# A change to a kernel

A Trainium2 kernel in raw Bass. Each change is traced through the code before it is run; then its result is given, and at the end why.

## The inputs

From the reference program:

~~~python
D_MODEL = 1024
BATCH = 1
SEQ = 256
DEPTH = 2
N_EVEN = (DEPTH + 1) // 2
N_ODD = DEPTH // 2
A_QK_DIM = 64
A_V_DIM = 2 * A_QK_DIM
A_WIDTH = D_MODEL // 2
A_HEADS = A_WIDTH // A_V_DIM
ROPE_DIM = A_QK_DIM // 4
ROPE_THETA = 500000.0
Q_BLOCK = 128
B_WIDTH = D_MODEL // 2
B_HEADS = 8
B_HEAD_DIM = B_WIDTH // B_HEADS
CONV_WIDTH = 4
LRU_C = 8.0
IN_WIDTH = 3 * A_WIDTH + 2 * B_WIDTH
POOL_WINDOWS = (2, 4, 8, 16)
POOL_GROUPS = len(POOL_WINDOWS)
POOL_GROUP_DIM = D_MODEL // POOL_GROUPS
FFN_DIM = 2816
N_EXPERTS = 8
TOP_K = 2
EXPERT_DIM = 3584
NORM_EPS = 1e-6
SUBLN_EPS = 1e-5
DEPTH_2 = 1
GRID_W = 64
CTX_LEN = 256
CHUNK = 64
F_TINY = 1e-30
DN_HEADS = 4
DN_DK = 128
DN_DV = 128
DN_QK = DN_HEADS * DN_DK
DN_V = DN_HEADS * DN_DV
CONV_K = 3
HG_HEADS = 4
HG_DK = 128
HG_DV = 128
HG_K = HG_HEADS * HG_DK
HG_V = HG_HEADS * HG_DV
N_GROUPS = 4
EXPERTS_PER_GROUP = 8
N_EXPERTS_2 = N_GROUPS * EXPERTS_PER_GROUP
TOP_K_IN_GROUP = 2
D_EXPERT = D_MODEL // 2
MOE_BLOCK = 128
def setup_inputs(seed=0):
    out = dict(first_inputs(seed))
    for name, value in second_inputs(seed + 1).items():
        if name != "x":
            out[name + "_2"] = value
    return out
def setup_inputs(seed=0):
    import zlib
    import numpy as np
    out = dict(_drawn_inputs(seed))
    spreads = {}
    factors = {'rg_ba': 8.0,
     'rg_bx': 8.0,
     'ctx_2': 4.888,
     'c_ctx_2': 8.0,
     'b_ada_2': 3.017,
     'g_mix_2': 8.0,
     'g_ffn_2': 5.401,
     'g_final_2': 7.408,
     'dn_norm_g_2': 8.0,
     'hg_norm_g_2': 8.0,
     'b_router_grp_2': 8.0,
     'b_router_exp_2': 35.772}
    for name, (base, spread) in spreads.items():
        noise = np.random.default_rng([zlib.crc32(name.encode()), seed]).standard_normal(out[name].shape)
        drawn = base * np.exp(spread * noise) if base else spread * noise
        out[name] = jnp.asarray(drawn.astype(out[name].dtype))
    for name, factor in factors.items():
        out[name] = (out[name] * factor).astype(out[name].dtype)
    return out
~~~

## The kernel

This version passes the check below. Parts that the changes do not touch are left out, as marked.

~~~python
import math
from contextlib import ExitStack
import numpy as np
import concourse.bass as bass
from concourse import mybir
F32 = mybir.dt.float32
ALU = mybir.AluOpType
ACT = mybir.ActivationFunctionType
AX = mybir.AxisListType
P = 128
D = 1024
KC = D // P
S = 256
NT = S // P
# ... lines 15 to 18 left out
E1, F1 = 8, 3584
E2, F2 = 32, 512
UW = 512
C1, C2 = 96, 64
NSLOT = 6
SLOT = 4096
# ... lines 25 to 27 left out
C_ID, C_ONE, C_LE, C_GE, C_IOTA = 0, 128, 256, 384, 512
# ... lines 29 to 37 left out
    at, out = 0, {}
# ... lines 39 to 100 left out
        for half in (0, 8):
# ... lines 102 to 105 left out
    s_, t_ = np.arange(S)[:, None], np.arange(S)[None, :]
# ... lines 107 to 110 left out
def build(nc, ins, out):
    ctx = ExitStack()
    with ctx:
        sems, count = {}, {}
        def sem(name):
            if name not in sems:
                sems[name] = ctx.enter_context(nc.semaphore(name))
            return sems[name]
# ... lines 119 to 128 left out
        def inc(name):
            if name not in shared:
                return sem(name)
            k = emitted[name] = emitted.get(name, 0) + 1
            group, value = place[name, k]
            emitted[group] = emitted.get(group, 0) + 1
            assert emitted[group] == value, (name, k)
            return sem(group)
        def at(name, value):
            if name not in shared:
                return sem(name), value
            group, total = place[name, value]
            return sem(group), total
        def sb(name, shape):
            return ctx.enter_context(nc.sbuf_tensor(name, shape, F32))
        ring = sb("ring", [P, NSLOT, SLOT])
        res = sb("res", [P, NT, D])
# ... lines 146 to 155 left out
        ps = ctx.enter_context(nc.psum_tensor("ps", [P, 8, 512], F32))
        def area(off, *dims):
            n = int(np.prod(dims))
            assert off + n <= NAR, (off, dims)
            v = arena[:, off:off + n]
            if len(dims) == 2:
# ... lines 162 to 167 stand in the diff
            n = int(np.prod(dims))
# ... lines 169 to 172 left out
            if len(dims) == 2:
                v = v.rearrange("p (a b) -> p a b", a=dims[0])
# ... lines 175 to 180 stand in the diff
                v = ps[:, b, 0:dims[0] * dims[1]].rearrange("p (a b) -> p a b", a=dims[0])
            return v
        ident = table[:, C_ID:C_ID + P]
        ones = table[:, C_ONE:C_ONE + P]
        tri_le = table[:, C_LE:C_LE + P]
        tri_ge = table[:, C_GE:C_GE + P]
        iota = table[:, C_IOTA:C_IOTA + P]
# ... lines 188 to 196 left out
        def over(ap, n):
            shape = list(ap.shape)
            return ap[..., None].to_broadcast(shape + [n])
# ... lines 200 to 229 left out
        brow = area(4096, D)
# ... lines 231 to 238 stand in the diff
        GcT = area(5632, 2, NT, P)
        ysb = area(6144, D)
# ... lines 241 to 250 left out
        mx1, mx2, dm, e2_, g1_, g2_ = sm(NT), sm(NT), sm(NT), sm(NT), sm(NT), sm(NT)
        i1_ = sm(NT)
        lgt = area(9216, NT, E2)
# ... lines 254 to 256 left out
        seli = area(9536, NT, E2)
        rank = area(9600, NT, E2 + 2)
        comb = area(9700, NT, E2 + 2)
        cmax, rnd, rndt = sm(1), sm(1), sm(1)
        rounds_i = [ctx.enter_context(nc.sbuf_tensor("rounds%d" % i, [P, 1], mybir.dt.int32)) for i in range(2)]
# ... lines 262 to 270 left out
        gsum, gmx, gprob = sm(NT), sm(NT), sm(NT)
# ... lines 272 to 284 left out
        WK = [[area(8192 + 4608 * d + 512 * i, H, P) for i in range(9)] for d in range(2)]
# ... lines 286 to 317 left out
        glrow = area(10240, D)
        wre = area(11264, KC, 36)
# ... lines 320 to 339 stand in the diff
                w = w[0]
# ... lines 341 to 350 left out
        FU = [(u * UW, min(UW, FFN - u * UW)) for u in range(-(-FFN // UW))]
# ... lines 352 to 357 left out
        plan += [("poolw", ins["pool_w"][0].rearrange("g (k p) n -> p (g k) n", p=P), 8, S, ("pool_y", 1))]
# ... lines 359 to 365 stand in the diff
        READ = {"k": ("k_proj", 4), "v": ("v2_proj", 4), "q": ("q_proj", 1), "zd": ("zd_proj", 1), "hq": ("hq_proj", 1),
# ... lines 367 to 369 left out
        plan2 += [("brd", *rows("w_br_dn_2", 0, 4), ("br", 4)), ("brh", *rows("w_br_hg_2", 0, 4), ("br", 8))]
# ... lines 371 to 381 stand in the diff
        def p1_count(s_, d, l):
# ... lines 383 to 393 left out
        def _(sp):
            def load(i, before):
                _, src, k, n, _ = entry(i)
                if before:
                    sp.wait_ge(*at(before[0], before[1]))
                if src is None:
# ... lines 400 to 447 stand in the diff
                            sp.wait_ge(*at("m2_u", need))
                        if part == 2 and need is not None:
                            sp.wait_ge(*at("m2_dn", need))
                        for j in range(2):
# ... lines 452 to 454 left out
                            dst = ring[:, s_, :].rearrange("p (k n) -> p k n", k=KC if part < 2 else 4)
# ... lines 456 to 460 left out
            def overflow_pairs():
                sp.wait_ge(*at("rounds2_ready", 1))
                rounds = sp.value_load(rounds_i[1][0:1, 0:1], min_val=1, max_val=8)
                with sp.If(rounds > 1):
                    sp.wait_ge(*at("m2_dn", PAIRS))
                    with sp.Fori(1, rounds) as r:
                        stream_pairs("x", r * PAIRS, [None] * NSLOT)
                        sp.wait_ge(*at("m2_dn", r * PAIRS + PAIRS))
                        sp.sem_inc(sem("rounds_streamed"), 1)
            before = [None] * NSLOT
            for i in range(len(plan)):
                if i == 1:
                    sp.wait_ge(*at("rows_in", 16 * (len(ROWS_A) + len(ROWS_B))))
                    sp.wait_ge(*at("x_in", 16))
# ... lines 475 to 487 stand in the diff
            stream_pairs("m", 0, before)
            overflow_pairs()
            sp.wait_ge(*at("result", 1))
            sp.dma_start(out[0].rearrange("(t p) d -> p t d", p=P), res[:, :, :]).then_inc(inc("out_stored"), 16)
            sp.wait_ge(*at("out_stored", 16))
        @block.tensor
        def _(pe):
            mm = nc.tensor.matmul
            def take(name):
                i = number[name]
                _, src, k, n, _ = entry(i)
                pe.wait_ge(*at("loaded%d" % (i % NSLOT), 16 * (i // NSLOT + 1)))
                return slot(i, k, n)
            def chain(outp, pairs):
                n = len(pairs)
                for i, (l, r) in enumerate(pairs):
                    last = mm(outp, l, r, start=(i == 0), stop=(i == n - 1))
                return last
# ... lines 506 to 533 left out
            def mlp_up(g, u, j, n, T, hsrc):
                if n >= 4:
                    pe.wait_ge(*at("act_ready", n - 3))
                chain(ps[:, n % 4, 0:T], [(g[:, k, j * P:(j + 1) * P], hsrc[:, k, :]) for k in range(KC)])
# ... lines 538 to 626 stand in the diff
                def gather(g, b):
                    pe.wait_ge(*at("m2_G", R * G_ + g + 1))
                    if not isinstance(g, int):
                        pe.wait_ge(*at("m2_added", (R * G_ + g) * 2 - 1))
                    elif x == "x":
                        pe.wait_ge(*at("m2_added", (R * G_ + g) * 2))
                    for k in range(KC):
                        chain(ps[:, 2 + k // 4, (k % 4) * P:(k % 4 + 1) * P],
                              [(xnA[:, t, k * P:(k + 1) * P], m_G[:, t, :]) for t in range(NT)])
                    for t in range(NT):
                        last = nc.tensor.transpose(ps[:, 7, t * P:(t + 1) * P], m_Gc[:, t, :], ident)
                    last.then_inc(inc("m2_gath"), 1)
                def scatter(k, b):
                    pe.wait_ge(*at("m2_y", R * PAIRS + k + 1))
                    pe.wait_ge(*at("m2_gcT", R * G_ + k + 1))
                    for t in range(NT):
                        for c in range(2):
                            last = mm(ps[:, (6 if t == 0 else 4) + c, :], GcT[:, 1 - b, t, :], ysb[:, c * 512:(c + 1) * 512],
                                      start=True, stop=True)
                        last.then_inc(inc("m2_scat"), 1)
                def pair(p, b):
                    x_ = xgT[:, b, :].rearrange("p (k c) -> p k c", k=KC)
# ... lines 649 to 678 left out
            def routed_pairs():
                pe.wait_ge(*at("sel2_ready", 1))
                E = E2
                mm(ps[:, 7, 0:E], tri_le, seli[:, 0, 0:E], start=True, stop=True)
                chain(ps[:, 7, E:2 * E], [(ones, seli[:, 0, 0:E]), (tri_le, seli[:, 1, 0:E])])
                chain(ps[:, 7, 2 * E:3 * E], [(ones, seli[:, 0, 0:E]), (ones, seli[:, 1, 0:E])]).then_inc(inc("rank2_sum"), 1)
                pe.wait_ge(*at("rounds2_ready", 1))
                pe.sem_inc(sem("m2_y"), 1)
                pairs_round("m", 0)
                rounds = pe.value_load(rounds_i[1][0:1, 0:1], min_val=1, max_val=8)
# ... lines 689 to 708 stand in the diff
            nc.tensor.transpose(ps[:, 7, 128:128 + NB], rowsB[0:NB, :], ident[0:NB, 0:NB]).then_inc(inc("colsT_ready"), 1)
# ... lines 710 to 797 left out
            for n in range(len(chunks) + 1):
# ... lines 799 to 803 left out
                if n >= 1:
                    u, j = chunks[n - 1]
                    d_ = take("fd%d" % u)
# ... lines 807 to 829 left out
            pe.wait_ge(*at("router1_in", 16))
# ... lines 831 to 837 stand in the diff
                chain(ps[:, 4 + m, S:2 * S], [(w[:, k, m * P:(m + 1) * P], hT[:, k, S:2 * S]) for k in range(KC)])
# ... lines 839 to 1101 left out
        def _(ve):
            V = nc.vector
            def done(ins_, name="ve_step"):
                count[name] = count.get(name, 0) + 1
                ins_.then_inc(inc(name), 1)
                ve.wait_ge(*at(name, count[name]))
# ... lines 1108 to 1128 left out
            def top(E, lg_, m, oh):
                done(V.tensor_reduce(m, lg_, AX.X, ALU.max))
                done(V.tensor_tensor(oh, lg_, over(m, E), ALU.is_equal))
# ... lines 1132 to 1147 stand in the diff
                    done(V.tensor_tensor(g1_, g1_, scale, ALU.mult))
                done(V.tensor_tensor(g2_, e2_, g1_, ALU.mult))
                done(V.tensor_tensor(o1, o1, over(g1_, E), ALU.mult))
                done(V.tensor_tensor(o2, o2, over(g2_, E), ALU.mult))
# ... lines 1152 to 1158 stand in the diff
                    done(V.tensor_scalar(rndt, cmax, float(k * C), None, ALU.is_gt))
                    done(V.tensor_tensor(rnd, rnd, rndt, ALU.add))
# ... lines 1161 to 1225 stand in the diff
                def select(g):
# ... lines 1227 to 1235 left out
                def add(k):
                    for t in range(NT):
                        ve.wait_ge(*at("m2_scat", (R * G_ + k) * 2 + t + 1))
                        a_ = facc[:, t, :].rearrange("p (c n) -> p c n", c=2)
                        o = 6 if t == 0 else 4
                        V.tensor_tensor(a_, a_, ps[:, o:o + 2, :], ALU.add).then_inc(inc("m2_added"), 1)
# ... lines 1242 to 1408 left out
            norm(4)
# ... lines 1410 to 1423 stand in the diff
            for t in range(NT):
# ... lines 1425 to 1477 left out
            for s_ in range(4):
# ... lines 1479 to 1510 left out
                for l in range(1, len(LEVELS)):
                    for d in range(2):
                        T, U = WK[d][4], WK[d][5]
# ... lines 1514 to 1653 left out
            for t in range(NT):
# ... lines 1655 to 1661 stand in the diff
                for b in range(2):
# ... lines 1663 to 1676 left out
        def _(ac):
            def act(*a, **k):
                return nc.scalar.activation(*a, **k)
            def done(ins_, name="ac_step"):
                count[name] = count.get(name, 0) + 1
                ins_.then_inc(inc(name), 1)
                ac.wait_ge(*at(name, count[name]))
            def norm(i, src=res, need=None):
# ... lines 1685 to 1688 left out
                done(last, "sumsq")
# ... lines 1690 to 1733 stand in the diff
                    ac.wait_ge(*at("m2_gath", R * G_ + g + 1))
                    act(GcT[:, b, :, :], ps[:, 7, 0:NT * P].rearrange("p (t q) -> p t q", t=NT), ACT.Copy).then_inc(inc("m2_gcT"), 1)
# ... lines 1736 to 1747 left out
            def routed_pairs():
                pairs_round("m", 0)
                rounds = ac.value_load(rounds_i[1][0:1, 0:1], min_val=1, max_val=8)
# ... lines 1751 to 1811 left out
            for n in range(FFN // P):
# ... lines 1813 to 1815 left out
                act(sgb[:, n % 4, :], ps[:, n % 4, 0:256], ACT.Silu).then_inc(inc("sg_ready"), 1)
            norm(2)
            ac.wait_ge(*at("ctx_in", 16))
# ... lines 1819 to 1826 stand in the diff
            done(act(kc, kc, ACT.Silu))
# ... lines 1828 to 1933 left out
            done(act(frow.rearrange("p (a b) -> p a b", a=2), ps[:, 4:6, :], ACT.Copy), "frow_ready")
# ... lines 1935 to 1941 stand in the diff
        def _(po):
            G = nc.gpsimd
            po.dma_start(res[:, :, :], ins["x"][0].rearrange("(t p) d -> p t d", p=P)).then_inc(inc("x_in"), 16)
            po.dma_start(table[:, :], ins["k_table"]).then_inc(inc("table_in"), 16)
            po.dma_start(const1, ins["k_table1"]).then_inc(inc("table1_in"), 16)
# ... lines 1947 to 2022 left out
    arrays, ins = {}, {}
# ... lines 2024 to 2028 left out
        ins[name] = nc.dram_tensor("in_" + name, a.shape, mybir.dt.from_np(a.dtype), kind="ExternalInput").ap()
# ... lines 2030 to 2033 left out
~~~

## The check

Each version is built for the chip and then run in the instruction-level simulator with its race detector on. The run must end, and the outputs must be finite and agree with the reference within bounds. A version can fail by a data race, a semaphore race, a deadlock, NaN or inf, wrong values, a read of memory that it has not written, or a refusal by the build. The simulator fills memory that was never written with NaN and refuses most reads of bytes that still belong to an earlier tile.

## Change 1, to the kernel above

~~~diff
--- before.py
+++ after.py
@@ -162,6 +162,8 @@
                 return v.rearrange("p (a b) -> p a b", a=dims[0])
             if len(dims) == 3:
                 return v.rearrange("p (a b c) -> p a b c", a=dims[0], b=dims[1])
+            if len(dims) == 4:
+                return v.rearrange("p (a b c d) -> p a b c d", a=dims[0], b=dims[1], c=dims[2])
             return v
         taken = [0]
         def sm(*dims):
@@ -175,6 +177,7 @@
             if len(dims) == 3:
                 v = v.rearrange("p (a b c) -> p a b c", a=dims[0], b=dims[1])
             return v
+        flat = ps[:, :, :].rearrange("p b n -> p (b n)")
         def bank(b, *dims):
             v = ps[:, b, :]
             if len(dims) == 2:
@@ -231,8 +234,11 @@
         poolT = area(5120, KC, S)
         rw1 = area(17000, KC, E1)
         xnA = xn
-        m_act = area(12288, 8, P)
-        m_sg = area(2048, 8, P)
+        un_sg = area(2048, 3, P)
+        un_actT = area(12288, 4, 3, 32)
+        un_act = area(12672, 3, P)
+        un_Gc = area(13056, NT, 3, 4, 32)
+        un_GcT = area(13824, 2, NT * 3, P)
         xgT = area(3072, 2, KC * P)
         m_G = area(5120, NT, P)
         m_Gc = area(5376, NT, P)
@@ -320,20 +326,6 @@
         brt = area(11600, 36)
         lg36 = area(11700, NT, 36)
         epsc = sm(1)
-        class Moe:
-            def __init__(self, n, experts, per, U, C, wg, wu, wd, load0):
-                self.n, self.experts, self.per, self.U, self.C, self.load0 = n, experts, per, U, C, load0
-                self.wg, self.wu, self.wd = wg, wu, wd
-                self.E = experts // per
-                self.W = per * C
-                self.chunks = 4 * self.E * U
-            def own(self, c):
-                o = self.C * (c // 4 if self.per > 1 else 0)
-                return slice(o, o + self.C)
-        def moe_sources(moe, e, j):
-            return (moe.wg[e, :, j * UW:(j + 1) * UW].rearrange("(k p) n -> p k n", p=P),
-                    moe.wu[e, :, j * UW:(j + 1) * UW].rearrange("(k p) n -> p k n", p=P),
-                    moe.wd[e, j * UW:(j + 1) * UW, :].rearrange("(k p) n -> p k n", p=P))
         def cols(name, c0, n=512, k=KC):
             w = ins[name]
             if len(w.shape) == 3:
@@ -359,7 +351,8 @@
         while len(plan) % NSLOT:
             plan.append(("pad%d" % len(plan), None, 0, 0, ("down_done", 1)))
         M1 = len(plan)
-        moe1 = Moe(1, E1, 1, F1 // UW, C1, ins["moe_wg"][0], ins["moe_wu"][0], ins["moe_wd"][0], M1)
+        U1 = F1 // UW
+        UNITS = E1 * U1
         number = {e[0]: i for i, e in enumerate(plan)}
         COL = {"k": 512, "v": 1024, "q": 0, "zd": 1536, "hq": 2064, "f0": 2576, "hi": 3600, "f1": 3088, "hz": 4112,
                "gd0": 4624, "gd1": 5136, "gh0": 5648, "gh1": 6160}
@@ -371,11 +364,10 @@
         plan2 += [("wo%d" % i, *cols("w_out_2", 512 * i), ("y2_ready", i + 1)) for i in range(2)]
         while len(plan2) % NSLOT:
             plan2.append(("padb%d" % len(plan2), None, 0, 0, ("y2_ready", 1)))
-        P2 = M1 + 3 * moe1.E * moe1.U
+        P2 = M1 + 3 * UNITS
         M2 = P2 + len(plan2)
         number.update({e[0]: P2 + i for i, e in enumerate(plan2)})
         PAIRS = E2 // 2
-        moe2 = Moe(2, E2, 2, 1, C2, ins["w_exp_gate_2"][0], ins["w_exp_up_2"][0], ins["w_exp_down_2"][0], M2)
         def entry(i):
             return plan[i] if i < M1 else plan2[i - P2]
         TILE = ((2, 3, 0, 1), (3, 2, 1, 0))
@@ -400,48 +392,39 @@
                     sp.sem_inc(sem("loaded%d" % (i % NSLOT)), 16)
                 else:
                     sp.dma_start(slot(i, k, n), src).then_inc(inc("loaded%d" % (i % NSLOT)), 16)
-            def load_unit(moe, x, e, j, par, gu, dn):
-                for t, src in enumerate(moe_sources(moe, e, j)):
-                    need = (gu, gu, dn)[t]
-                    if isinstance(need, tuple):
-                        sp.wait_ge(*at(need[0], need[1]))
-                    elif need is not None:
-                        sp.wait_ge(*at("m%d_%s" % (moe.n, "dn" if t == 2 else "gu"), need))
-                    s_ = 3 * par + t
-                    dst = ring[:, s_, :].rearrange("p (k n) -> p k n", k=KC if t < 2 else 4)
-                    sp.dma_start(dst, src).then_inc(inc("%sloaded%d" % ("" if x == "m" else "x%d_" % moe.n, s_)), 16)
-            def stream(moe, x, R, first):
-                per = 2 * moe.U
-                def unit(p, w):
-                    v = p * per + w
-                    e, j = 2 * p + w // moe.U, w % moe.U
-                    load_unit(moe, x, e, j, w % 2, R + 4 * v - 4, R + 4 * v)
-                for w in range(per):
-                    if w < 2:
-                        for t, src in enumerate(moe_sources(moe, w // moe.U, w % moe.U)):
-                            s_ = 3 * w + t
+            def stream_units(x, R, first):
+                def load(e, w, j, up, down):
+                    for t, (name, k) in enumerate((("moe_wg", KC), ("moe_wu", KC), ("moe_wd", 4))):
+                        s_ = 3 * (w % 2) + t
+                        if up is None:
                             if first[s_]:
                                 sp.wait_ge(*at(first[s_][0], first[s_][1]))
-                            dst = ring[:, s_, :].rearrange("p (k n) -> p k n", k=KC if t < 2 else 4)
-                            sp.dma_start(dst, src).then_inc(inc("%sloaded%d" % ("" if x == "m" else "x%d_" % moe.n, s_)), 16)
-                    else:
-                        unit(0, w)
-                with sp.Fori(1, moe.E // 2) as p:
-                    for w in range(per):
-                        unit(p, w)
-            def overflow(moe):
-                sp.wait_ge(*at("rounds%d_ready" % moe.n, 1))
-                N = moe.chunks
-                rounds = sp.value_load(rounds_i[moe.n - 1][0:1, 0:1], min_val=1, max_val=8)
+                        elif t < 2:
+                            sp.wait_ge(*at("m1_up", up))
+                        else:
+                            sp.wait_ge(*at("m1_dn", down))
+                        src = ins[name][0][e, :, j * UW:(j + 1) * UW] if t < 2 else ins[name][0][e, j * UW:(j + 1) * UW, :]
+                        sp.dma_start(ring[:, s_, :].rearrange("p (k n) -> p k n", k=k), src.rearrange("(k p) n -> p k n", p=P))\
+                            .then_inc(inc("%sloaded%d" % ("" if x == "m" else "x1_", s_)), 16)
+                for w in range(2 * U1):
+                    n = R * UNITS + w - 1
+                    load(w // U1, w, w % U1, n if w >= 2 else None, n)
+                with sp.Fori(1, E1 // 2) as p:
+                    for w in range(2 * U1):
+                        n = R * UNITS + 2 * U1 * p + w - 1
+                        load(2 * p + w // U1, w, w % U1, n, n)
+            def overflow_units():
+                sp.wait_ge(*at("rounds1_ready", 1))
+                rounds = sp.value_load(rounds_i[0][0:1, 0:1], min_val=1, max_val=8)
                 with sp.If(rounds > 1):
-                    sp.wait_ge(*at("m%d_dn" % moe.n, N + 4))
+                    sp.wait_ge(*at("m1_dn", UNITS))
                     with sp.Fori(1, rounds) as r:
-                        stream(moe, "x", r * N, [None] * NSLOT)
-                        sp.wait_ge(*at("m%d_dn" % moe.n, r * N + N + 4))
+                        stream_units("x", r, [None] * NSLOT)
+                        sp.wait_ge(*at("m1_dn", r * UNITS + UNITS))
                         sp.sem_inc(sem("rounds_streamed"), 1)
             def stream_pairs(x, R, first):
                 def load_pair(p, need):
-                    for part, w in enumerate((moe2.wg, moe2.wu, moe2.wd)):
+                    for part, w in enumerate([ins[n][0] for n in ("w_exp_gate_2", "w_exp_up_2", "w_exp_down_2")]):
                         if part == 0 and need is not None:
                             sp.wait_ge(*at("m2_g", need))
                         if part == 1 and need is not None:
@@ -475,13 +458,9 @@
                     sp.wait_ge(*at("table_in", 16))
                 load(i, before[i % NSLOT])
                 before[i % NSLOT] = plan[i][4]
-            stream(moe1, "m", 0, before)
-            overflow(moe1)
-            def tail_of(moe):
-                n = moe.chunks
-                g_, d_ = "m%d_gu" % moe.n, "m%d_dn" % moe.n
-                return [(g_, n - 4), (g_, n - 4), (d_, n), (g_, n), (g_, n), (d_, n + 4)]
-            before = tail_of(moe1)
+            stream_units("m", 0, before)
+            overflow_units()
+            before = [("m1_up", UNITS - 1), ("m1_up", UNITS - 1), ("m1_dn", UNITS - 1), ("m1_up", UNITS), ("m1_up", UNITS), ("m1_dn", UNITS)]
             for i in range(P2, M2):
                 load(i, before[i % NSLOT])
                 before[i % NSLOT] = entry(i)[4]
@@ -538,89 +517,84 @@
                 last = chain(ps[:, n % 4, 256:256 + T], [(u[:, k, j * P:(j + 1) * P], hsrc[:, k, :]) for k in range(KC)])
                 last.then_inc(inc("gu_ready"), 1)
                 return last
-            def moe_round(moe, x, R):
-                C, U, E = moe.W, moe.U, moe.E
-                N = moe.chunks
-                nm = "m%d_" % moe.n
-                ld = "" if x == "m" else "x%d_" % moe.n
-                ld0 = moe.load0 // NSLOT if x == "m" else (R - 1) * (E * U // 2)
+            def units_round(x, R):
+                ld = "" if x == "m" else "x1_"
+                ld0 = M1 // NSLOT if x == "m" else (R - 1) * (UNITS // 2)
+                G_ = E1 + 1
                 def gather(g, b):
-                    pe.wait_ge(*at(nm + "G", R * (E + 1) + g + 1))
-                    pe.wait_ge(*at(nm + "added", R * (E + 1) + g))
+                    pe.wait_ge(*at("m1_G", R * G_ + g + 1))
+                    if isinstance(g, int) and x == "x":
+                        pe.wait_ge(*at("m1_added", (R * G_ + g) * 2))
                     for k in range(KC):
-                        chain(ps[:, 2 + k // 4, (k % 4) * C:(k % 4 + 1) * C],
-                              [(xnA[:, t, k * P:(k + 1) * P], m_G[:, t, 0:C]) for t in range(NT)])
+                        chain(ps[:, 5 + k // 4, (k % 4) * C1:(k % 4 + 1) * C1],
+                              [(xnA[:, t, k * P:(k + 1) * P], m_G[:, t, 0:C1]) for t in range(NT)])
                     for t in range(NT):
-                        last = nc.tensor.transpose(ps[0:C, 6, t * P:(t + 1) * P], m_Gc[:, t, 0:C], ident)
-                    last.then_inc(inc(nm + "gath"), 1)
+                        for r in range(3):
+                            i = 3 * t + r
+                            to = ps[:, 7, i * P:(i + 1) * P] if i < 4 else ps[:, 1 + i, 4 * C1:512]
+                            last = nc.tensor.transpose(to, un_Gc[:, t, r, :, :].rearrange("p q s -> p (q s)"), ident)
+                    last.then_inc(inc("m1_gath"), 1)
                 def scatter(k, b):
-                    pe.wait_ge(*at(nm + "y", R * E + k + 1))
-                    pe.wait_ge(*at(nm + "gcT", R * (E + 1) + k + 1))
-                    pe.wait_ge(*at(nm + "xg", R * (E + 1) + k + 1))
+                    pe.wait_ge(*at("m1_y", R * E1 + k + 1))
+                    pe.wait_ge(*at("m1_gcT", R * G_ + k + 1))
                     for t in range(NT):
-                        for c in range(2):
-                            last = mm(ps[:, (6 if t == 0 else 2) + c, :], GcT[0:C, 1 - b, t, :], ysb[0:C, c * 512:(c + 1) * 512],
-                                      start=True, stop=True)
-                        last.then_inc(inc(nm + "scat"), 1)
-                def expert(e, b, v, half):
-                    par0 = (b * U) % 2
-                    n0 = R * N + 4 * v
-                    x_ = xgT[:, b, 0:KC * C].rearrange("p (k c) -> p k c", k=KC)
-                    pe.wait_ge(*at(nm + "xg", R * (E + 1) + e + 1))
-                    def where(c, q):
-                        j = c // 4
-                        return (par0 + j) % 2, half + q + (par0 + j) // 2
-                    def up(c, q=0):
-                        par, hf = where(c, q)
-                        if c % 4 == 0:
-                            for s_ in (3 * par, 3 * par + 1):
-                                pe.wait_ge(*at("%sloaded%d" % (ld, s_), (ld0 + hf) * 16 + 16))
-                        pe.wait_ge(*at(nm + "act", n0 + 8 * q + c + 3))
-                        for half_, s_ in ((0, 3 * par), (1, 3 * par + 1)):
-                            w = ring[:, s_, :].rearrange("p (k n) -> p k n", k=KC)
-                            last = chain(ps[:, c % 2, 256 * half_:256 * half_ + C],
-                                         [(w[:, k, (c % 4) * P:(c % 4 + 1) * P], x_[:, k, :]) for k in range(KC)])
-                        last.then_inc(inc(nm + "gu"), 1)
-                    def down(c, q=0):
-                        par, hf = where(c, q)
-                        if c % 4 == 0:
-                            pe.wait_ge(*at("%sloaded%d" % (ld, 3 * par + 2), (ld0 + hf) * 16 + 16))
-                        pe.wait_ge(*at(nm + "act", n0 + 8 * q + c + 5))
-                        w = ring[:, 3 * par + 2, :].rearrange("p (k n) -> p k n", k=4)
-                        for h_ in range(2):
-                            last = mm(ps[0:C, 4 + h_, :], m_act[:, c % (4 * moe.per), 0:C], w[:, c % 4, h_ * 512:(h_ + 1) * 512],
-                                      start=(c == 0), stop=(c == 4 * U - 1))
-                        last.then_inc(inc(nm + "dn"), 1)
+                        for r in range(3):
+                            for q in range(4):
+                                last = mm(ps[:, 4 + q, t * S:(t + 1) * S], un_GcT[32 * q:32 * q + 32, 1 - b, 3 * t + r, :],
+                                          ysb[32 * q:32 * q + 32, r * S:(r + 1) * S], start=(r == 0), stop=(r == 2))
+                    last.then_inc(inc("m1_scat"), 1)
+                def expert(e, b, n0, h0):
+                    x_ = xgT[:, b, 0:KC * C1].rearrange("p (k c) -> p k c", k=KC)
+                    def up(j):
+                        w = b * U1 + j
+                        par = w % 2
+                        for s_ in (3 * par, 3 * par + 1):
+                            pe.wait_ge(*at("%sloaded%d" % (ld, s_), (ld0 + h0 + w // 2) * 16 + 16))
+                        gu = ring[:, 3 * par:3 * par + 2, :].rearrange("p m (k n) -> p m k n", k=KC)
+                        for r in range(3):
+                            for k in range(KC):
+                                for q in range(4):
+                                    last = mm(flat[32 * q:32 * q + 32, S * r:S * r + S], x_[:, k, 32 * r:32 * r + 32],
+                                              gu[:, :, k, q * P:(q + 1) * P], start=(k == 0), stop=(k == KC - 1))
+                        last.then_inc(inc("m1_up"), 1)
+                    def turn(j):
+                        pe.wait_ge(*at("m1_act", n0 + j + 1))
+                        for r in range(3):
+                            last = nc.tensor.transpose(ps[:, 2, r * P:(r + 1) * P], un_act[:, r, :], ident)
+                        last.then_inc(inc("m1_T"), 1)
+                    def down(j):
+                        w = b * U1 + j
+                        s_ = 3 * (w % 2) + 2
+                        pe.wait_ge(*at("%sloaded%d" % (ld, s_), (ld0 + h0 + w // 2) * 16 + 16))
+                        pe.wait_ge(*at("m1_aT", n0 + j + 1))
+                        if j == 0:
+                            pe.wait_ge(*at("m1_added", (R * G_ + e) * 2 + 2))
+                        d_ = ring[:, s_, :].rearrange("p (k n) -> p k n", k=4)
+                        for c in range(4):
+                            for r in range(3):
+                                for q in range(4):
+                                    last = mm(flat[32 * q:32 * q + 32, 3 * 512 + S * r:3 * 512 + S * r + S], un_actT[:, c, r, :],
+                                              d_[:, c, q * S:(q + 1) * S], start=(j == 0 and c == 0 and r != 1),
+                                              stop=(j == U1 - 1 and c == 3), skip_group_check=True)
+                        last.then_inc(inc("m1_dn"), 1)
+                    pe.wait_ge(*at("m1_xg", R * G_ + e + 1))
                     up(0)
                     scatter(e, b)
-                    if U == 2:
-                        for c in range(7):
-                            if c == 6:
-                                gather(e + 1, 1 - b)
-                            up(c + 1)
-                            down(c)
-                    else:
-                        for c in range(4):
-                            up(c + 1)
-                            down(c)
-                        with pe.Fori(0, (U - 3) // 2) as q:
-                            for c in range(4, 12):
-                                up(c + 1, q)
-                                down(c, q)
-                        for c in range(4 * U - 8, 4 * U - 1):
-                            if c == 4 * U - 2:
-                                gather(e + 1, 1 - b)
-                            up(c + 1)
-                            down(c)
-                    down(4 * U - 1)
+                    turn(0)
+                    for j in range(1, U1):
+                        up(j)
+                        down(j - 1)
+                        turn(j)
+                    gather(e + 1, 1 - b)
+                    down(U1 - 1)
                 gather(0, 0)
-                with pe.Fori(0, E // 2) as p:
+                with pe.Fori(0, E1 // 2) as p:
                     for b in range(2):
-                        expert(2 * p + b, b, 2 * U * p + U * b, U * p + (b * U) // 2)
-                scatter(E, 0)
+                        expert(2 * p + b, b, R * UNITS + 2 * U1 * p + U1 * b, U1 * p)
+                scatter(E1, 0)
             def pairs_round(x, R):
                 ld = "" if x == "m" else "x2_"
-                ld0 = moe2.load0 // NSLOT if x == "m" else (R - 1) * PAIRS
+                ld0 = M2 // NSLOT if x == "m" else (R - 1) * PAIRS
                 G_ = PAIRS + 1
                 def weights(s_, k):
                     return ring[:, s_, :].rearrange("p (k n) -> p k n", k=k)
@@ -689,20 +663,19 @@
                 with pe.If(rounds > 1):
                     with pe.Fori(1, rounds) as r:
                         pairs_round("x", r)
-            def routed(moe):
-                pe.wait_ge(*at("sel%d_ready" % moe.n, 1))
-                E = moe.experts
+            def routed_units():
+                pe.wait_ge(*at("sel1_ready", 1))
+                E = E1
                 mm(ps[:, 7, 0:E], tri_le, seli[:, 0, 0:E], start=True, stop=True)
                 chain(ps[:, 7, E:2 * E], [(ones, seli[:, 0, 0:E]), (tri_le, seli[:, 1, 0:E])])
-                chain(ps[:, 7, 2 * E:3 * E], [(ones, seli[:, 0, 0:E]), (ones, seli[:, 1, 0:E])]).then_inc(inc("rank%d_sum" % moe.n), 1)
-                pe.wait_ge(*at("rounds%d_ready" % moe.n, 1))
-                pe.sem_inc(sem("m%d_dn" % moe.n), 4)
-                pe.sem_inc(sem("m%d_y" % moe.n), 1)
-                moe_round(moe, "m", 0)
-                rounds = pe.value_load(rounds_i[moe.n - 1][0:1, 0:1], min_val=1, max_val=8)
+                chain(ps[:, 7, 2 * E:3 * E], [(ones, seli[:, 0, 0:E]), (ones, seli[:, 1, 0:E])]).then_inc(inc("rank1_sum"), 1)
+                pe.wait_ge(*at("rounds1_ready", 1))
+                pe.sem_inc(sem("m1_y"), 1)
+                units_round("m", 0)
+                rounds = pe.value_load(rounds_i[0][0:1, 0:1], min_val=1, max_val=8)
                 with pe.If(rounds > 1):
                     with pe.Fori(1, rounds) as r:
-                        moe_round(moe, "x", r)
+                        units_round("x", r)
             pe.wait_ge(*at("table_in", 16))
             pe.wait_ge(*at("rows_in", 16 * (len(ROWS_A) + len(ROWS_B))))
             nc.tensor.transpose(ps[:, 7, 0:NA], rowsA[0:NA, :], ident[0:NA, 0:NA])
@@ -831,7 +804,7 @@
             for t in range(NT):
                 last = chain(ps[:, 6, t * E1:(t + 1) * E1], [(hTx[:, k, t * P:(t + 1) * P], rw1[:, k, :]) for k in range(KC)])
             last.then_inc(inc("logits_ready"), 1)
-            routed(moe1)
+            routed_units()
             w = take("k")
             pe.wait_ge(*at("res_ready", 4))
             for m in range(4):
@@ -1132,16 +1105,15 @@
                 done(V.scalar_tensor_tensor(oh, oh, -64.0, iota[:, None, 0:E].to_broadcast([P, NT, E]), ALU.mult, ALU.add))
                 done(V.tensor_reduce(i1_, oh, AX.X, ALU.min))
                 done(V.tensor_tensor(oh, oh, over(i1_, E), ALU.is_equal))
-            def route(moe, lg_, scale):
-                E, C = moe.experts, moe.C
+            def route(i, E, C, lg_, scale):
                 o1, o2, s_ = oh1[:, :, 0:E], oh2[:, :, 0:E], seli[:, :, 0:E]
                 top(E, lg_, mx1, o1)
                 l2 = lgm[:, :, 0:E]
                 done(V.scalar_tensor_tensor(l2, o1, -BIG, lg_, ALU.mult, ALU.add))
                 top(E, l2, mx2, o2)
-                done(V.tensor_tensor(s_, o1, o2, ALU.add), "sel%d_ready" % moe.n)
-                done(V.tensor_tensor(dm, mx2, mx1, ALU.subtract), "top%d_diff" % moe.n)
-                ve.wait_ge(*at("top%d_exp" % moe.n, 1))
+                done(V.tensor_tensor(s_, o1, o2, ALU.add), "sel%d_ready" % i)
+                done(V.tensor_tensor(dm, mx2, mx1, ALU.subtract), "top%d_diff" % i)
+                ve.wait_ge(*at("top%d_exp" % i, 1))
                 done(V.tensor_scalar(g1_, e2_, 1.0, None, ALU.add))
                 done(V.reciprocal(g1_, g1_))
                 if scale is not None:
@@ -1152,7 +1124,7 @@
                 V.memset(comb[:, :, E:E + 2], 0.0)
                 V.memset(rank[:, :, E:E + 2], -1.0)
                 done(V.tensor_tensor(comb[:, :, 0:E], o1, o2, ALU.add))
-                ve.wait_ge(*at("rank%d_sum" % moe.n, 1))
+                ve.wait_ge(*at("rank%d_sum" % i, 1))
                 done(V.tensor_reduce(cmax, ps[:, 7, 2 * E:3 * E], AX.X, ALU.max))
                 done(V.tensor_scalar(rnd, cmax, float(C), 1.0, ALU.is_gt, ALU.add))
                 for k in range(2, -(-S // C)):
@@ -1161,65 +1133,51 @@
                 done(V.tensor_tensor(rank[:, :, 0:E], ps[:, 7, 0:2 * E].rearrange("p (t e) -> p t e", t=NT), s_, ALU.mult))
                 done(V.tensor_scalar(rank[:, :, 0:E], rank[:, :, 0:E], -1.0, None, ALU.add))
                 done(V.memset(ysb, 0.0))
-                done(V.memset(GcT[:, 1, :, :], 0.0))
-                done(V.tensor_copy(rounds_i[moe.n - 1][:, :], rnd), "rounds%d_ready" % moe.n)
-            def moe_round(moe, x, R, acc, copy):
-                C, U, E, W, per = moe.C, moe.U, moe.E, moe.W, moe.per
-                N = moe.chunks
-                nm = "m%d_" % moe.n
+                done(V.memset(un_GcT[:, 1, :, :] if i == 1 else GcT[:, 1, :, :], 0.0))
+                done(V.tensor_copy(rounds_i[i - 1][:, :], rnd), "rounds%d_ready" % i)
+            def units_round(x, R, copy):
+                G_ = E1 + 1
                 def select(g):
                     for t in range(NT):
-                        for j in range(per):
-                            o, e = C * j, (slice(per * g + j, per * g + j + 1) if isinstance(g, int) else bass.ds(per * g + j, 1))
-                            V.tensor_scalar(m_G[:, t, o:o + C], iota[:, 0:C], rank[:, t, e], None, ALU.is_equal)
-                            last = V.tensor_scalar(m_Gc[:, t, o:o + C], iota[:, 0:C], rank[:, t, e], comb[:, t, e], ALU.is_equal, ALU.mult)
-                    last.then_inc(inc(nm + "G"), 1)
+                        e = slice(g, g + 1) if isinstance(g, int) else bass.ds(g, 1)
+                        V.tensor_scalar(m_G[:, t, 0:C1], iota[:, 0:C1], rank[:, t, e], None, ALU.is_equal)
+                        spread = iota[:, 0:C1].rearrange("p (r s) -> p r s", r=3)[:, :, None, :].to_broadcast([P, 3, 4, 32])
+                        last = V.tensor_scalar(un_Gc[:, t, :, :, :], spread, rank[:, t, e], comb[:, t, e], ALU.is_equal, ALU.mult)
+                    last.then_inc(inc("m1_G"), 1)
                 def gathered(g, b):
-                    ve.wait_ge(*at(nm + "gath", R * (E + 1) + g + 1))
-                    copy(xgT[:, b, 0:KC * W].rearrange("p (k c) -> p k c", k=KC)).then_inc(inc(nm + "xg"), 1)
-                def act(n, c):
-                    i, own = c % (4 * per), moe.own(c)
-                    ve.wait_ge(*at(nm + "sg", n + 1))
-                    ve.wait_ge(*at(nm + "dn", n + 1))
-                    V.tensor_tensor(m_act[:, i, own], m_sg[:, i, own], ps[:, i % 2, 256 + own.start:256 + own.stop], ALU.mult)\
-                        .then_inc(inc(nm + "act"), 1)
+                    ve.wait_ge(*at("m1_gath", R * G_ + g + 1))
+                    copy(xgT[:, b, 0:KC * C1].rearrange("p (k c) -> p k c", k=KC)).then_inc(inc("m1_xg"), 1)
                 def add(k):
+                    ve.wait_ge(*at("m1_scat", R * G_ + k + 1))
                     for t in range(NT):
-                        ve.wait_ge(*at(nm + "scat", (R * (E + 1) + k) * 2 + t + 1))
-                        for c in range(2):
-                            last = V.tensor_tensor(acc[:, t, c * 512:(c + 1) * 512], acc[:, t, c * 512:(c + 1) * 512],
-                                                   ps[:, (6 if t == 0 else 2) + c, :], ALU.add)
-                    last.then_inc(inc(nm + "added"), 1)
+                        a_ = res[:, t, :].rearrange("p (q n) -> p q n", q=4)
+                        V.tensor_tensor(a_, a_, ps[:, 4:8, t * S:(t + 1) * S], ALU.add).then_inc(inc("m1_added"), 1)
+                up_ = flat[:, 0:3 * S].rearrange("p (r m n) -> p r m n", r=3, m=2)[:, :, 1, :]
                 select(0)
                 gathered(0, 0)
-                with ve.Fori(0, E // 2) as p:
+                with ve.Fori(0, E1 // 2) as p:
                     for b in range(2):
                         e = 2 * p + b
-                        n0 = R * N + 4 * U * e
+                        n0 = R * UNITS + 2 * U1 * p + U1 * b
                         select(e + 1)
-                        act(n0, 0)
-                        add(e)
-                        for c in range(1, 4 * per):
-                            act(n0 + c, c)
-                        if per == 1:
-                            with ve.Fori(1, U) as j:
-                                for c in range(4):
-                                    act(n0 + 4 * j + c, c)
+                        for j in range(U1):
+                            ve.wait_ge(*at("m1_sg", n0 + j + 1))
+                            V.tensor_tensor(un_act, un_sg, up_, ALU.mult).then_inc(inc("m1_act"), 1)
+                            if j == 0:
+                                add(e)
                         gathered(e + 1, 1 - b)
-                add(E)
-            def routed(moe, acc, copy):
-                done(V.memset(m_act, 0.0))
-                ve.sem_inc(sem("m%d_act" % moe.n), 4)
-                moe_round(moe, "m", 0, acc, copy)
-                ve.wait_ge(*at("m%d_added" % moe.n, moe.E + 1))
-                rounds = ve.value_load(rounds_i[moe.n - 1][0:1, 0:1], min_val=1, max_val=8)
+                add(E1)
+            def routed_units(copy):
+                units_round("m", 0, copy)
+                ve.wait_ge(*at("m1_added", 2 * E1 + 2))
+                rounds = ve.value_load(rounds_i[0][0:1, 0:1], min_val=1, max_val=8)
                 with ve.If(rounds > 1):
                     with ve.Fori(1, rounds) as r:
-                        V.tensor_scalar(rank[:, :, 0:moe.experts + moe.per], rank[:, :, 0:moe.experts + moe.per], -float(moe.C), None, ALU.add).then_inc(inc("x%d_rank" % moe.n), 1)
-                        V.memset(ysb, 0.0).then_inc(inc("x%d_rank" % moe.n), 1)
-                        ve.wait_ge(*at("x%d_rank" % moe.n, 2 * r))
-                        moe_round(moe, "x", r, acc, copy)
-                        ve.wait_ge(*at("m%d_added" % moe.n, (r + 1) * (moe.E + 1)))
+                        V.tensor_scalar(rank[:, :, 0:E1 + 1], rank[:, :, 0:E1 + 1], -float(C1), None, ALU.add).then_inc(inc("x1_rank"), 1)
+                        V.memset(ysb, 0.0).then_inc(inc("x1_rank"), 1)
+                        ve.wait_ge(*at("x1_rank", 2 * r))
+                        units_round("x", r, copy)
+                        ve.wait_ge(*at("m1_added", (r + 1) * (2 * E1 + 2)))
                         ve.sem_inc(sem("rounds_added"), 1)
             def pairs_round(x, R, copy):
                 G_ = PAIRS + 1
@@ -1410,14 +1368,14 @@
             norm_copy(2, colA("ln_ffn_odd", 0, 8))
             ve.wait_ge(*at("logits_ready", 1))
             done(V.tensor_copy(lgt[:, :, 0:E1], ps[:, 6, 0:NT * E1].rearrange("p (t e) -> p t e", t=NT)))
-            route(moe1, lgt[:, :, 0:E1], None)
+            route(1, E1, C1, lgt[:, :, 0:E1], None)
             gain = colA("ln_ffn_odd", 0, 8)
             def copy1(x_):
-                C = moe1.W
+                C = C1
                 for b in range(2):
-                    last = V.tensor_tensor(x_[:, 4 * b:4 * b + 4, :], bank(2 + b, 4, C), over(gain[:, 4 * b:4 * b + 4], C), ALU.mult)
+                    last = V.tensor_tensor(x_[:, 4 * b:4 * b + 4, :], bank(5 + b, 4, C), over(gain[:, 4 * b:4 * b + 4], C), ALU.mult)
                 return last
-            routed(moe1, res, copy1)
+            routed_units(copy1)
             done(V.memset(lams[:, 7:8], 0.0), "res_ready")
             norm(5)
             ve.wait_ge(*at("fgrow_in", 16))
@@ -1655,7 +1613,7 @@
                 last = V.tensor_tensor(lgt[:, t, :].rearrange("p (g e) -> p g e", g=4), lg36[:, t, 4:36].rearrange("p (g e) -> p g e", g=4),
                                        over(goh[:, t, :], 8), ALU.add)
             done(last)
-            route(moe2, lgt, gprob)
+            route(2, E2, C2, lgt, gprob)
             done(V.memset(facc, 0.0))
             def copy2(x_):
                 C = P
@@ -1690,44 +1648,38 @@
                 ac.wait_ge(*at("ms_ready", i + 1))
                 done(act(lnv, ms, ACT.Ln))
                 done(act(rstd, lnv, ACT.Exp, scale=-0.5), "rstd_ready")
-            def route(moe):
-                ac.wait_ge(*at("top%d_diff" % moe.n, 1))
-                done(act(e2_, dm, ACT.Exp), "top%d_exp" % moe.n)
-                ac.wait_ge(*at("rounds%d_ready" % moe.n, 1))
-            def moe_round(moe, x, R):
-                C, U, E = moe.W, moe.U, moe.E
-                N = moe.chunks
-                nm = "m%d_" % moe.n
-                def silu(n, c):
-                    i, own = c % (4 * moe.per), moe.own(c)
-                    ac.wait_ge(*at(nm + "gu", n + 1))
-                    ac.wait_ge(*at(nm + "act", n + 1))
-                    act(m_sg[:, i, own], ps[:, i % 2, own], ACT.Silu).then_inc(inc(nm + "sg"), 1)
+            def route(i):
+                ac.wait_ge(*at("top%d_diff" % i, 1))
+                done(act(e2_, dm, ACT.Exp), "top%d_exp" % i)
+                ac.wait_ge(*at("rounds%d_ready" % i, 1))
+            def units_round(x, R):
+                G_ = E1 + 1
                 def turned(g, b):
-                    ac.wait_ge(*at(nm + "gath", R * (E + 1) + g + 1))
-                    act(GcT[0:C, b, :, :], ps[0:C, 6, 0:NT * P].rearrange("p (t q) -> p t q", t=NT), ACT.Copy).then_inc(inc(nm + "gcT"), 1)
+                    ac.wait_ge(*at("m1_gath", R * G_ + g + 1))
+                    act(un_GcT[:, b, 0:4, :].rearrange("p i q -> p (i q)"), ps[:, 7, :], ACT.Copy)
+                    ac.wait_ge(*at("m1_xg", R * G_ + g + 1))
+                    act(un_GcT[:, b, 4:6, :], ps[:, 5:7, 4 * C1:512], ACT.Copy).then_inc(inc("m1_gcT"), 1)
+                gate = flat[:, 0:3 * S].rearrange("p (r m n) -> p r m n", r=3, m=2)[:, :, 0, :]
                 turned(0, 0)
-                with ac.Fori(0, E // 2) as p:
+                with ac.Fori(0, E1 // 2) as p:
                     for b in range(2):
                         e = 2 * p + b
-                        n0 = R * N + 4 * U * e
-                        if moe.per == 1:
-                            with ac.Fori(0, U) as j:
-                                for i in range(4):
-                                    silu(n0 + 4 * j + i, i)
-                        else:
-                            for c in range(4 * U):
-                                silu(n0 + c, c)
+                        n0 = R * UNITS + 2 * U1 * p + U1 * b
+                        for j in range(U1):
+                            ac.wait_ge(*at("m1_up", n0 + j + 1))
+                            act(un_sg, gate, ACT.Silu).then_inc(inc("m1_sg"), 1)
+                            ac.wait_ge(*at("m1_T", n0 + j + 1))
+                            act(un_actT.rearrange("p c r s -> p r c s"), ps[:, 2, 0:3 * P].rearrange("p (r c s) -> p r c s", r=3, c=4), ACT.Copy)\
+                                .then_inc(inc("m1_aT"), 1)
                         turned(e + 1, 1 - b)
-                        ac.wait_ge(*at(nm + "dn", n0 + 4 * U + 4))
-                        act(ysb[0:C, 0:512], ps[0:C, 4, :], ACT.Copy)
-                        act(ysb[0:C, 512:D], ps[0:C, 5, :], ACT.Copy).then_inc(inc(nm + "y"), 1)
-            def routed(moe):
-                moe_round(moe, "m", 0)
-                rounds = ac.value_load(rounds_i[moe.n - 1][0:1, 0:1], min_val=1, max_val=8)
+                        ac.wait_ge(*at("m1_dn", n0 + U1))
+                        act(ysb[:, 0:3 * S], flat[:, 3 * 512:3 * 512 + 3 * S], ACT.Copy).then_inc(inc("m1_y"), 1)
+            def routed_units():
+                units_round("m", 0)
+                rounds = ac.value_load(rounds_i[0][0:1, 0:1], min_val=1, max_val=8)
                 with ac.If(rounds > 1):
                     with ac.Fori(1, rounds) as r:
-                        moe_round(moe, "x", r)
+                        units_round("x", r)
             def pairs_round(x, R):
                 G_ = PAIRS + 1
                 def turned(g, b):
@@ -1819,8 +1771,8 @@
             norm(3, cres, ("poolT_copied", 1))
             ac.wait_ge(*at("hTc_ready", 1))
             norm(4, res, ("res_ready", 3))
-            route(moe1)
-            routed(moe1)
+            route(1)
+            routed_units()
             norm(5, res, ("res_ready", 4))
             norm(6, res, ("res_ready", 5))
             ac.wait_ge(*at("kc_conv", 1))
@@ -1935,7 +1887,7 @@
             gdf = oh2[:, :, 0:4]
             ac.wait_ge(*at("grp_shift", 1))
             done(act(gdf, gdf, ACT.Exp), "grp_exp")
-            route(moe2)
+            route(2)
             routed_pairs()
             norm(8, res, ("res_ready", 7))
         @block.gpsimd
~~~

### Trace

**Step 1, the hunks in order.**
- `area` gains a four-dim view. `flat` views all PSUM as 4096 columns.
- `m_act` and `m_sg` go. New: `un_sg` 2048-2431, `un_actT` 12288-12671, `un_act` 12672-13055, `un_Gc` 13056-13823, `un_GcT` 13824-15359.
- `Moe` goes; `U1 = 7`, `UNITS = 56`, `P2 = M1 + 168`.
- SP: `stream_units` and `overflow_units` fill ring slots 0-5, waiting on `m1_up` and `m1_dn`; the tail list changes.
- PE: `units_round` uses column tiles for up and down, row tiles for scatter, and new `m1_T`.
- DVE: `route` takes numbers; `select`, `add` and the product change; `copy1` reads banks 5 and 6.
- ACT: SiLU over three groups, a copy of the transposes (`m1_aT`), and `turned` over six blocks.

**Step 2, stream counts.** Does a load overwrite weights still in use? Unit w=2 waits `m1_up` and `m1_dn` >= 1, the release of unit 0, which shared its slots. At w=13 both waits are 12. For p=1, w=0: n=13, with units 0-12 done and unit 12 the slot's owner. For p=3, w=13: n=54, owner 53 released. On PE, `(ld0 + h0 + w // 2) * 16 + 16` with h0=7p gives each parity seven loads per p, and 14 units do split seven and seven. The round has 28 loads per parity, matching `UNITS // 2` and 168/6. In the tail, even slots were last read by unit 54 (`m1_up` 55) and odd ones by unit 55 (56); both down waits are 56.

**Step 3, can SP and PE stall each other?** The gate load of unit w follows SP's wait for `m1_dn` >= w-2. PE runs up(w) after down(w-2), or after the preceding expert's final down at a boundary. Every required release is earlier in PE order, so no cycle appears.

**Step 4, up.** The output is `flat[32q:32q+32, 256r:256r+256]`: bank 0 low, bank 0 high, bank 1 low. Stationary data is [128,32], moving [128,2,128], 256 columns. Does start at r=1 damage r=0? The Trainium skill's PSUM page says first_mm clears bits, not data, over a bank and the written quadrants; r=0 has ended in all four quadrants by then. Column tiles q touch disjoint quadrants. Gate is columns 0-127 of each group and up is 128-255, as `gate` and `up_` select. Bank 1's upper half is never read.

**Step 5, reuse of banks 0-2 and activation buffers.** ACT waits `m1_up` and writes `un_sg`; DVE waits `m1_sg`, reads both and increments `m1_act`; PE's turn(j) waits it before up(j+1). Could DVE replace `un_act` while turn(j) reads it? ACT waits `m1_T` before the next SiLU, and DVE waits that SiLU, so no. ACT's next `un_actT` write waits turn(j+1), behind down(j) on PE, where matmuls complete in order. Bank 2 is rewritten only after down(j) waited `m1_aT`. At an expert boundary the same chains hold, n0 advancing by 7.

**Step 6, layout and accumulation of down.** `un_act` partition is 32q+s and free index is n; transposed, the partition is n and free is (q,s). The `(r c s)` copy gives `un_actT[n,c,r,s]`, matching weight row 128c+n. Down writes bank 3 low, bank 3 high, bank 4 low. Is missing start for r=1 an error? At c=0 all r=0 starts precede r=1 and clear the bank's bits in each quadrant; r=0 sets only its own columns. Thus r=1 overwrites first and adds later. A start at r=1 would have harmed r=0. r=2 starts in bank 4.

**Step 7, bank 4 is shared with scatter.** scatter(0) writes 4-7, then down(0) waits `m1_added` >= 2; add(0) increments once for each t. For e=7 it waits 16, and the last add ends at 18. scatter(e+1) waits `m1_y`: the initial increment plus e+1 experts. ACT has read banks 3 and 4 by then. R=1 begins at y=9, and its wait is 8+0+1.

**Step 8, scatter.** `ysb[32q+s, 256r+n]` holds slot 32r+s, output column 256q+n. `un_Gc[t,r,q,s]` repeats each weight over q, so transposition puts slot 32r+s on partition 32q+s. Both operands start at 32q, K=32, and output spans 128 partitions. Do row tiles collide? The skill's PSUM page warns that different row tiles may not write one bank concurrently; here q alone chooses bank `4 + q`. t=1's start clears bits only after t=0's sums are complete. Output columns t*256 match `add`'s reads.

**Step 9, gather.** Eight 96-column groups fill columns 0-383 of banks 5 and 6. Transposes 0-3 fill bank 7; 4 and 5 use columns 384-511 of banks 5 and 6. DVE and ACT could both read banks 5/6, a collision; ACT's wait on `m1_xg` between its two copies closes it. scatter waits `m1_gcT`, behind both readers. gather(e+1) comes after PE waited for add(e). In overflow, gather(0) waits `m1_added` >= 18R.

**Step 10, selection buffers and initial data.** `select(e+1)` follows `gathered(e)`, whose `m1_gath` wait covers both reads. `turned(e+1)` overwrites the half read by scatter(e), earlier than that gather on PE. xgT's opposite half belonged to expert e-1. Initially `ysb` and `un_GcT[:,1]` are zeroed before `rounds1_ready`. Select(8) uses rank -1 and comb 0. `ysb`'s unused columns 768-1023 are not scattered here. In overflow the old matrices meet zeroed `ysb`. All four quadrants of every read PSUM range are written.

**Step 11, additions to `res`.** Is the same-engine read after write ordered? add(e) increments `m1_added`, PE waits it in down(0), and later `m1_scat` releases add(e+1). add(8) follows expert 7, so the chain covers it.

**Step 12, operands and space.** The spread operand is [P,3,4,32] on both sides with one-column scalars of equal dtype; the product has one PSUM input. No matmul output crosses a bank, and ACT/DVE views span banks without leaving PSUM. The new areas adjoin without overlap. Arena columns 13312-15359 were outside old `m_act`; definitions that could be live there are among lines left out. Uses of removed names and semaphore grouping there are also not visible.

**Step 13, weighing.** Printed lines show no wrong count, unowned read or unordered bank use. The riskiest access is down's r=2 output into bank 4, closed by `pe.wait_ge(*at("m1_added", (R * G_ + e) * 2 + 2))`; second is the unstarted half of bank 3, closed by r=0's start. The remaining doubt is the unseen arena map. The forecast is a pass.

Verdict before the run: it passes the check (chance of passing: 82 in 100).

### Result

The version passed the check. It also gave the right result on a Trainium2 chip.

## Why change 1 passed

A near version failed with a data race:

~~~text
PsumBankConflict: PSUM bank conflict (core 0): Activation READ(ps) and the earlier DVE READ(ps) both use PSUM bank 5, partitions 0-31, and nothing orders them: the earlier instruction is DVE instruction #222 and engine Activation is only synchronized with DVE instructions through #221.
Prior Instruction I-9836 : DVE TensorTensor wait:S[m1_gath]>=1 out=[dt.float32@arena_set+3072:[[18700, 128], [1, 384]]] in=[dt.float32@ps_set+2560:[[4096, 128], [1, 384]], dt.float32@pA_set+57:[[65, 128], [1, 4], [0, 96]]] op=AluOpType.mult 
[cut]
~~~

From that version to this one:

~~~diff
--- before.py
+++ after.py
@@ -543,5 +543,5 @@
                                 last = mm(ps[:, 4 + q, t * S:(t + 1) * S], un_GcT[32 * q:32 * q + 32, 1 - b, 3 * t + r, :],
                                           ysb[32 * q:32 * q + 32, r * S:(r + 1) * S], start=(r == 0), stop=(r == 2))
-                        last.then_inc(inc("m1_scat"), 1)
+                    last.then_inc(inc("m1_scat"), 1)
                 def expert(e, b, n0, h0):
                     x_ = xgT[:, b, 0:KC * C1].rearrange("p (k c) -> p k c", k=KC)
@@ -1149,6 +1149,6 @@
                     copy(xgT[:, b, 0:KC * C1].rearrange("p (k c) -> p k c", k=KC)).then_inc(inc("m1_xg"), 1)
                 def add(k):
+                    ve.wait_ge(*at("m1_scat", R * G_ + k + 1))
                     for t in range(NT):
-                        ve.wait_ge(*at("m1_scat", (R * G_ + k) * 2 + t + 1))
                         a_ = res[:, t, :].rearrange("p (q n) -> p q n", q=4)
                         V.tensor_tensor(a_, a_, ps[:, 4:8, t * S:(t + 1) * S], ALU.add).then_inc(inc("m1_added"), 1)
@@ -1658,4 +1658,5 @@
                     ac.wait_ge(*at("m1_gath", R * G_ + g + 1))
                     act(un_GcT[:, b, 0:4, :].rearrange("p i q -> p (i q)"), ps[:, 7, :], ACT.Copy)
+                    ac.wait_ge(*at("m1_xg", R * G_ + g + 1))
                     act(un_GcT[:, b, 4:6, :], ps[:, 5:7, 4 * C1:512], ACT.Copy).then_inc(inc("m1_gcT"), 1)
                 gate = flat[:, 0:3 * S].rearrange("p (r m n) -> p r m n", r=3, m=2)[:, :, 0, :]
~~~

The easiest place to break is after `gather`. It puts both `xgT` data (columns 0-383) and one `un_Gc` transpose (columns 384-511) in each of banks 5 and 6. DVE reads the first part in `copy1` and ACT reads the second in `turned`. Both are released by the same `m1_gath` count. The columns are disjoint, but the PSUM skill page makes bank × quadrant the unit of collision, and reads against reads count.

In `turned`, the wait `ac.wait_ge(*at("m1_xg", R * G_ + g + 1))` stands between the bank-7 copy and the copy of `ps[:, 5:7, 4 * C1:512]`. `m1_xg` is raised by the last of DVE's two reads, and its count g + 1 matches `gathered(g, b)`.

The near version lacks that wait. Its message names an Activation read and DVE instruction #222, both on bank 5. #222 waits `S[m1_gath]>=1`, reads 384 columns from `ps_set+2560` and writes `arena_set+3072`. That is `copy1` with b=0 for gather 0. The ACT operand is cut off, but in `units_round` ACT reads bank 5 only in the copy of `ps[:, 5:7, 4 * C1:512]`, so that copy is the partner. Activation was ordered only through #221, which fits the last instruction of `select(0)`, reached through PE's `m1_G` wait and `m1_gath`. The diff also moves `m1_scat` from once per t to once after both. Before that move, DVE's add for t=0 could read banks 4-7 while PE wrote t=1 into them. The message does not report that second hazard.

The passing version also ran correctly on the chip. A chip run of the near version: not run.

The trace in hindsight. The forecast was right. Step 9 decided it: it names the DVE and ACT reads of banks 5 and 6 as a collision and closes it with ACT's wait on `m1_xg`, the wait missing from the near version. One clause of step 2 is false: "both down waits are 56". The tail list gives slot 2 `("m1_dn", UNITS - 1)`, which is 55, and slot 5 `("m1_dn", UNITS)`, which is 56. The 55 is enough, because slot 2 was last read by unit 54, whose down is the 55th. Recounted: 28 loads per parity, owner unit 53 at count 54, 18 additions per round, y = 9 at R=1, and the area bounds up to 15359. Step 12 left the arena map and the grouping of semaphores open, in left-out lines; the pass settles both for the inputs used. Whether those inputs reach the overflow rounds is not shown, so the counts for R=1 rest on the code alone.

To carry over. When a change places operands for two engines in one PSUM bank, check that their reads are ordered against each other as well as after the matmul, since a shared producer count leaves read against read open even at disjoint columns.
